# A change to a kernel

A Trainium2 kernel in raw Bass. Each change is traced through the code before it is run; then its result is given, and at the end why.

## The inputs

From the reference program:

~~~python
D_MODEL = 1024
BATCH = 1
SEQ = 512
DEPTH = 1
PLE_DIM = 256
D_MIX = D_MODEL
W_GRP = D_MIX // 4
N_HEADS_GRP = 4
HEAD_DIM = W_GRP // N_HEADS_GRP
GMLP_CHUNK = 128
RGLRU_CONV = 4
RGLRU_C = 8.0
HGRN_CHUNK = 64
POOL_WINDOWS = (2, 4, 8, 16)
D_FF = 2816
FFN_CONV = 3
EPS = 1e-6
COLS_A = 2 * W_GRP
COLS_B = 2 * W_GRP
COLS_C = 4 * W_GRP
COLS_D = W_GRP
OFF_B = COLS_A
OFF_C = OFF_B + COLS_B
OFF_D = OFF_C + COLS_C
D_PROJ = OFF_D + COLS_D
DEPTH_2 = 2
HEAD_DIM_2 = 64
ATTN_Q_HEADS = 8
ATTN_KV_HEADS = 2
ATTN_GROUP = ATTN_Q_HEADS // ATTN_KV_HEADS
ATTN_WIDTH = ATTN_Q_HEADS * HEAD_DIM_2
ATTN_KV_WIDTH = ATTN_KV_HEADS * HEAD_DIM_2
WINDOW = 128
ATTN_BLOCK = 128
RWKV_HEADS = 8
RWKV_WIDTH = RWKV_HEADS * HEAD_DIM_2
DECAY_LORA = 64
ICLR_LORA = 64
GATE_LORA = 128
RWKV_SIZES = (RWKV_WIDTH, RWKV_WIDTH, RWKV_WIDTH, DECAY_LORA, ICLR_LORA, GATE_LORA)
RWKV_COLS = sum(RWKV_SIZES)
RWKV_LN_EPS = 64e-5
RET_HEADS = 8
RET_WIDTH = RET_HEADS * HEAD_DIM_2
RET_CHUNK = 128
def setup_inputs(seed=0):
    out = dict(first_inputs(seed))
    for name, value in second_inputs(seed + 1).items():
        if name != "x":
            out[name + "_2"] = value
    return out
def setup_inputs(seed=0):
    import zlib
    import numpy as np
    out = dict(_drawn_inputs(seed))
    spreads = {}
    factors = {'a_ln_g': 8.0,
     'a_ln_b': 7.787,
     'b_ba': 8.0,
     'b_bx': 8.0,
     'c_norm_g': 5.286,
     'norm2_g': 2.71,
     'norm3_g': 26.327,
     'attn_q_norm_g_2': 8.0,
     'attn_k_norm_g_2': 8.0,
     'attn_sinks_2': 147.906,
     'rwkv_w2_2': 8.0,
     'rwkv_a0_2': 3.614,
     'rwkv_k_k_2': 7.183,
     'rwkv_k_a_2': 5.912,
     'rwkv_lnx_g_2': 6.065,
     'rwkv_lnx_b_2': 5.984,
     'norm2_g_2': 2.706}
    for name, (base, spread) in spreads.items():
        noise = np.random.default_rng([zlib.crc32(name.encode()), seed]).standard_normal(out[name].shape)
        drawn = base * np.exp(spread * noise) if base else spread * noise
        out[name] = jnp.asarray(drawn.astype(out[name].dtype))
    for name, factor in factors.items():
        out[name] = (out[name] * factor).astype(out[name].dtype)
    return out
~~~

## The kernel

This version passes the check below. Parts that the changes do not touch are left out, as marked.

~~~python
from contextlib import ExitStack
import numpy as np
import concourse.bass as bass
from concourse import mybir
F32, F32R, U32 = mybir.dt.float32, mybir.dt.float32r, mybir.dt.uint32
ACT, ALU = mybir.ActivationFunctionType, mybir.AluOpType
AX = mybir.AxisListType
P = 128
T = 512
NT = T // P
D = 1024
DC = D // P
LAYERS = 2
HD = 64
CH = 64
FFC = 2816 // P
# ... lines 17 to 58 left out
    lev = [(i[:, None] // (2 * m) == i[None, :] // (2 * m)) & (i[:, None] % (2 * m) < m) & (i[None, :] % (2 * m) >= m)
           for m in (1, 2, 4, 8, 16, 32, 64)]
# ... lines 61 to 76 left out
RWKV = [("w2", (4, P)), ("a2", (4, P)), ("g2", (4, P)), ("rwmask", (2 * CH,)), ("lev", (6, CH)),
# ... lines 78 to 80 left out
def build(nc, dram, out):
    ctx = ExitStack()
    with ctx:
# ... lines 84 to 99 left out
        K = {}
# ... lines 101 to 126 left out
        z_rw, rw_at = place("z_rw", (14, T))
        z_rt, rt_at = place("z_rt", (16, T))
# ... lines 129 to 161 left out
        rstd_fin, sumsq_fin = z_rt[:, 15, :], z_rt[:, 14, :]
# ... lines 163 to 182 left out
        bank = [ctx.enter_context(nc.psum_tensor(f"bank{s}", [P, T], F32)) for s in range(6)]
# ... lines 184 to 190 left out
        acc_free = [sem(f"acc_free{s}") for s in range(2)]
# ... lines 192 to 199 left out
        s1 = {n: sem("b1_" + n) for n in (
            "z", "vT", "iev", "act1", "vn", "wm", "sv", "conv", "ri", "sig", "la", "ea", "mlt", "scan", "hx", "rh", "hl", "qs", "lv",
            "ex", "qk", "sc", "scev", "sca", "free", "ed", "edx", "kh", "qe", "khT", "khv", "o", "kv", "st", "on", "os", "osq", "pool", "dwy", "sqr",
            "gel", "sil")}
        s2 = {n: sem("rw_" + n) for n in (
            "z", "lora_in", "wa", "sig", "kks", "L", "exp", "nrm_in", "nrm", "rn", "root", "kh", "ops", "tr", "tok",
            "sc", "scev", "g1", "tl", "y", "yi", "g", "xt", "gev", "w", "wev", "au", "auev", "tq", "tev", "qev", "dd", "y0", "st",
            "yo", "gd", "ysq", "yvar", "yroot", "gate", "done")}
# ... lines 208 to 277 left out
        def _(pool):
# ... lines 279 to 328 left out
            top, low, both = slice(0, HD), slice(HD, P), slice(0, P)
# ... lines 330 to 338 left out
            double(A, B, 2, low, 0)
# ... lines 340 to 347 left out
            double(A, B, 8, low, 1)
# ... lines 349 to 358 left out
            with pool.Fori(0, LAYERS) as l:
# ... lines 360 to 362 left out
                for j in range(4):
                    high_part(0, I + 2 * j + 1, DC * P)
                    for lev in range(1, 6):
                        if lev == 3:
                            low_part(0, I + 2 * j + 1, DC * P)
                        elif lev == 4:
                            high_part(1, I + 2 * j + 1, DC * P)
                        elif lev == 5:
# ... lines 371 to 373 left out
                        elif lev > 2:
# ... lines 375 to 382 left out
                    nc.gpsimd.tensor_tensor(x[:, 2 * j:2 * j + 2, :], x[:, 2 * j:2 * j + 2, :],
                                            z_rt[:, 15:16, :].to_broadcast([P, 2, T]), ALU.mult)
# ... lines 385 to 392 left out
        def _(pe):
# ... lines 394 to 396 left out
            def mm(o, a, b, first, last, shared=False):
                return nc.tensor.matmul(o, a, b, start=first, stop=last, skip_group_check=shared)
            def slot(s, I, a, chunks, early=False):
# ... lines 400 to 404 left out
                pe.wait_ge(acc_free[s], I + 1)
# ... lines 406 to 417 left out
            def late(s, I, a, chunks, ready, count, order=None):
                pe.wait_ge(w_split[s], I + 2)
                pe.wait_ge(acc_free[s], I + 1)
# ... lines 421 to 441 left out
            def hid_slots(I, n, count, ahead=0):
# ... lines 443 to 445 left out
                else:
                    pe.wait_ge(w_split[0], I + 2)
                    pe.wait_ge(acc_free[0], I + 1)
# ... lines 449 to 452 left out
                    pe.wait_ge(acc_free[1], I + 1)
# ... lines 454 to 526 left out
            for lev in range(8):
                pe.wait_ge(s1["qk"], lev + 1)
                for half in range(2):
                    if count >= 12:
                        pe.wait_ge(s1["sca"], count - 11)
                    elif count >= 2:
                        pe.wait_ge(s1["scev"], count - 1)
                    elif count == 0:
# ... lines 535 to 545 left out
                if lev == 0:
                    pe.wait_ge(s1["z"], 7)
                    pe.wait_ge(s1["sig"], 1)
# ... lines 549 to 583 left out
                        last = mm(bank[4 + j][p * HD:(p + 1) * HD, n * P:(n + 1) * P], itok[:, n, h * HD:(h + 1) * HD],
                                  att[:, n // 2, p, 2 * (n % 2) + j, :], False, True, True)
                last.then_inc(s1["os"], 1)
            pe.wait_ge(s1["pool"], 1)
            for j in range(2):
                last = mm(bank[2 + j][:], K["dw"][:, j, :], z[:, 12 + j, :], True, True)
            last.then_inc(s1["dwy"], 1)
            slot(0, B1_IN + 3, yy, four)
            for j in range(2):
                pe.wait_ge(s1["osq"], j + 1)
                head_sums(bank[j][:], m1["ta"][:, j, :]).then_inc(s1["on"], 1)
            slot(1, B1_IN + 3, yy, four)
            rest = range(4, DC)
            late(0, B1_IN + X_OUT, yy, rest, y_ready, 4, (2, 3, 0, 1))
            slot(1, B1_IN + X_OUT, yy, rest)
            slots(X_OUT - 1, B1_IN + X_OUT + 1, yy, rest)
            I = feed_forward(B1_IN + 2 * X_OUT, 0, DC, 2, 10)
            late(0, I, xg, full, xg_ready, 2 * DC)
            stats(3)
            slot(1, I, em, range(2))
            with pe.Fori(1, PE_PAIRS) as i:
                slot(0, I + i, xg, full, early=True)
                slot(1, I + i, em, range(2), early=True)
            stats(4)
            with pe.Fori(0, LAYERS) as l:
                I = B1_PAIRS + l * LAYER_PAIRS
                def after(name, j, k, per):
                    pe.wait_ge(s2[name], l * 4 * per + j * per + k)
                    pe.sem_inc(pe_turn, 1)
                def part(s, I, lo, hi):
                    for k in range(lo, hi):
                        if k == 0:
                            pe.wait_ge(w_half[s], I + 1)
                            pe.sem_inc(pe_turn, 1)
                            pe.wait_ge(acc_free[s], I + 1)
                            pe.sem_inc(pe_turn, 1)
                        if k == 2 * DC:
                            pe.wait_ge(w_split[s], I + 2)
                            pe.sem_inc(pe_turn, 1)
                        w, v, c = (w_hi, w_hi, w_lo)[k // DC], (xg_hi, xg_lo, xg_hi)[k // DC], k % DC
                        last = mm(acc[s][:], w[:, s, c * P:(c + 1) * P], v[:, c, :], k == 0, k == 3 * DC - 1, True)
                        if k == 2 * DC - 1:
                            last.then_inc(hi_done[s], 1)
                        if k == 3 * DC - 1:
                            last.then_inc(slot_done[s], 1)
                both = [(0, 0), (1, 1), (0, 1), (1, 0)]
                corners = [(0, 0), (0, 1), (1, 0), (1, 1)]
                half = [slice(0, HD), slice(HD, P)]
                def chunk(n, c):
                    return slice(n * P + c * CH, n * P + (c + 1) * CH)
                def col(n):
                    return slice(n * CH, (n + 1) * CH)
                def other(p, c):
                    return half[c if p == 0 else 1 - c]
                def lora(j):
                    mm(bank[0][:], K["w2"][0:HD, j, :], z_rw[0:HD, 12, :], True, True)
                    mm(bank[5][:], K["a2"][HD:P, j, :], z_rw[HD:P, 12, :], True, True).then_inc(s2["wa"], 1)
                def sums(j, k):
                    if k == 3:
                        after("kks", j, 1, 1)
                        after("nrm_in", j, 1, 1)
                    to, frm, at = bank[k // 2], rw[("sq", "bon")[k // 2]], slice(k % 2 * 2 * P, (k % 2 + 1) * 2 * P)
                    last = head_sums(to[:, at], frm[:, at])
                    if k == 0:
                        last.then_inc(s2["nrm"], 1)
# ... lines 649 to 655 stand in the diff
                    passes = 0
                    def fill(k):
                        nonlocal passes
                        while k:
                            s, lo = passes // 24, passes % 24
                            n = min(k, 24 - lo)
                            part(s % 2, F + s // 2, lo, lo + n)
                            passes, k = passes + n, k - n
# ... lines 664 to 670 stand in the diff
                    for n in range(NT):
                        last = nc.tensor.transpose(bank[5][:, n * P:(n + 1) * P], rw["bon"][:, n * P:(n + 1) * P], K["ident"][:])
                    last.then_inc(s2["tr"], 1)
                    fill(3)
                    if j > 0:
                        after("yroot", j - 1, 1, 1)
                    after("ops", j, 1, 1)
                    for n in range(NT):
                        for p, c in both:
                            last = mm(bank[3 + p][half[c], n * P:(n + 1) * P], rw["eM"][half[p], chunk(n, c)],
                                      rw["AR"][half[p], n, :, half[c]], True, True)
                    last.then_inc(s2["sc"], 1)
                    for n in range(NT):
                        nc.tensor.transpose(bank[1][:, n * P:(n + 1) * P], rw["Dl"][:, n * P:(n + 1) * P], K["ident"][:])
                    after("tok", j, 1, 2)
                    for n in range(NT):
                        for p, c in both:
# ... lines 688 to 695 stand in the diff
                    fill(14)
                    for lev in range(1, 6):
                        after("tl", j, lev, 6)
                        if lev == 1:
                            after("tok", j, 2, 2)
                            after("g1", j, 1, 1)
                        else:
                            after("xt", j, 2 * (lev - 1), 8)
                        for n in range(NT):
                            for p, c in corners:
                                last = mm(bank[1 + p][other(p, c), col(n)], rw["TL"][half[c], lev % 2, p, n, :], X[half[c], p, n, :], True, True)
                        last.then_inc(s2["y"], 2)
                        if lev == 2:
                            fill(3)
                            after("scev", j, 4, 4)
                            for n in range(NT):
                                for p, c in corners:
                                    last = mm(bank[(5, 0)[p]][other(p, c), col(n)],
                                              SCK[half[c], p, n, 0, :], rw["tokV"][half[c], n, half[p]], True, True)
                            last.then_inc(s2["w"], 1)
                        elif lev == 3 and j < 3:
# ... lines 717 to 722 stand in the diff
                        after("yi", j, 2 * lev, 10)
                        for n in range(NT):
                            for p, c in corners:
                                h = other(p, c)
                                last = mm(bank[3 + p][half[c], col(n)], Y[h, p, n, :], G[h, p, n, :], True, True)
                        last.then_inc(s2["g"], 2)
                        fill(4 if lev == 3 and j < 3 else 5)
                    after("wev", j, 1, 1)
                    after("gev", j, 11, 11)
                    for n in range(NT):
                        for p, c in corners:
                            h = other(p, c)
                            last = mm(bank[p][half[c], n * P:(n + 1) * P], G[h, p, n, :],
                                      AW[h, n, p].rearrange("p a b -> p (a b)"), True, True)
                    last.then_inc(s2["au"], 1)
                    fill(4 if j < 3 else 3)
                    after("auev", j, 2, 2)
                    for n in range(NT):
                        for p, c in both:
                            last = mm(bank[c][half[p], n * P:(n + 1) * P], AU[half[c], p, n, 0, :],
                                      SCB[half[c], p, n, 1:3, :].rearrange("p a b -> p (a b)"), True, True)
                    last.then_inc(s2["tq"], 1)
                    for n in range(NT):
                        for p, c in both:
                            mm(bank[2 + c][half[p], col(n)], SCB[half[c], p, n, 2, :], AU[half[c], p, n, 1, :], n == 0, False, True)
                    for n in range(NT):
                        for p, c in both:
# ... lines 750 to 755 stand in the diff
                    for n in range(NT):
                        for p, c in both:
# ... lines 758 to 764 stand in the diff
                        n, c = i // 2, i % 2
                        after("st", j, i, 7)
                        if i < 2 * NT - 1:
                            for p in range(2):
                                last = mm(bank[2 + c][half[p], col(n)], rw["T"][half[p], n, c, :], rw["S"][half[p], i, :], False, True, True)
                            last.then_inc(s2["dd"], 1)
                        for p in range(2):
                            last = mm(bank[4 + c][half[p], col(n)], rw["S"][half[p], i, :], rw["AR"][half[p], n, 1, half[c]], False, True, True)
                        if j < 3 and 1 < i < 6:
                            sums(j + 1, 5 - i)
                        elif i < 2 * NT - 1 and passes < 96:
                            fill(1 if j == 3 else 2 if i == 1 else 96 - passes)
                    assert passes == 96
                    last.then_inc(s2["yo"], 1)
                late(0, I, xg, full, xg_ready, DC * (2 * l + 3))
                stats(2 * l + 5)
                slot(1, I, xg, full)
                with pe.Fori(1, 3) as i:
                    for s in range(2):
                        slot(s, I + i, xg, full)
                pe.wait_ge(s2["lora_in"], l + 1)
                pe.sem_inc(pe_turn, 1)
                pe.wait_ge(layer_in, load_wait * (1 + len(RWKV)) * (l + 1))
                pe.sem_inc(pe_turn, 1)
                lora(0)
                with pe.Fori(3, RW_PAIRS - 1) as i:
                    for s in range(2):
                        slot(s, I + i, xg, full)
                slot(0, I + RW_PAIRS - 1, xg, full)
                for k in range(3, -1, -1):
                    sums(0, k)
                slot(1, I + RW_PAIRS - 1, xg, full)
                I = I + RW_PAIRS
                for j in range(4):
                    rwkv_pair(j)
                I = I + RET_PAIRS
                def query_sums(i):
                    pe.wait_ge(s4["sq"], AT_PAIRS * l + i + 1)
                    pe.sem_inc(pe_turn, 1)
                    for c in range(2 * i, 2 * i + 2):
                        last = head_sums(bank[c][:], an["sq"][:, c, :])
                    last.then_inc(s4["ss"], 1)
                def key_sums():
                    pe.wait_ge(s4["sq"], AT_PAIRS * l + AT_PAIRS)
                    pe.sem_inc(pe_turn, 1)
                    head_sums(bank[4][:], an["sq"][:, 4, :])
                    for n in range(NT):
                        last = nc.tensor.transpose(bank[5][:, n * P:(n + 1) * P], z_at[:, 5, n * P:(n + 1) * P], K["ident"][:])
                    last.then_inc(s4["ss"], 1)
# ... lines 814 to 819 stand in the diff
                slot(0, I + 2, xg, full)
                after("done", 3, 1, 1)
                query_sums(1)
                slot(1, I + 2, xg, full)
                I = I + AT_PAIRS
                pe.wait_ge(s4["root"], AT_PAIRS * l + 1)
                pe.sem_inc(pe_turn, 1)
                pe.wait_ge(s2["done"], l * NT + NT)
                pe.sem_inc(pe_turn, 1)
                pe.wait_ge(retat_in, load_wait * len(RETAT) * (l + 1))
                pe.sem_inc(pe_turn, 1)
                O = I
                def after(sems, name, n, k=1, per=1):
                    pe.wait_ge(sems[name], (l * NT + n) * per + k)
                    pe.sem_inc(pe_turn, 1)
                def rotate(n):
                    after(s3, "rev", n)
                    mm(bank[0][:], K["swap"][:], tile_of(z_rt, 0, 4, n), True, True)
                    mm(bank[1][:], K["swap"][:], tile_of(z_rt, 4, 4, n), True, True).then_inc(s3["sw"], 1)
                def values(n):
                    if n == 0:
                        pe.wait_ge(s4["root"], AT_PAIRS * l + AT_PAIRS)
                        pe.sem_inc(pe_turn, 1)
                    for j in range(4):
                        last = nc.tensor.transpose(bank[5][:, j * P:(j + 1) * P], z_rt[:, 12 + j, n * P:(n + 1) * P], K["ident"][:])
                    last.then_inc(s3["vT"], 1)
                def attend(n):
                    after(s4, "kc", n)
                    for j in range(4):
                        for p in range(2):
                            r = slice(p * HD, (p + 1) * HD)
                            seen = P if n == 0 else 0
                            last = mm(bank[2 * p + j // 2][:, (j % 2) * 2 * P + seen:(j % 2 + 1) * 2 * P], z_at[r, j, n * P:(n + 1) * P],
                                      an["k"][r, j // 2, n * P + seen:(n + 2) * P], True, True)
                    last.then_inc(s4["sc"], 1)
                rotate(0)
                for n in range(NT):
                    F = O + 2 * n
                    if n == 0:
                        part(0, F, 0, 10)
                        key_sums()
                        part(0, F, 10, 24)
                        values(0)
                    else:
                        slot(0, F, xg, full)
                    after(s3, "rot", n)
                    for j in range(4):
                        for p in range(2):
                            r = slice(p * HD, (p + 1) * HD)
                            last = mm(bank[2 + p][:, j * P:(j + 1) * P], rt["kr"][r, j, :], rt["qr"][r, j, :], True, True)
                    if n > 0:
                        after(s3, "root", n - 1)
                    if n < NT - 1:
                        for j in range(4):
                            last = nc.tensor.transpose(bank[4][:, j * P:(j + 1) * P], rt["kr"][:, j, :], K["ident"][:])
                    last.then_inc(s3["sc"], 1)
                    slot(1, F, y1, four)
                    after(s3, "kz", n)
                    after(s3, "vt", n)
                    if n > 0:
                        for j in range(4):
                            js = slice(j * P, (j + 1) * P)
                            mm(bank[0][:, js], rt["R"][:, j, :], rt["qx"][:, j, :], j == 0, False, True)
                    for h in range(8):
                        j, p = h // 2, h % 2
# ... lines 885 to 943 left out
        def _(dve):
            v = nc.vector
            for s in range(2):
                dve.sem_inc(acc_free[s], 1)
            def tt(o, a, b, op=ALU.mult):
                return v.tensor_tensor(o, a, b, op)
# ... lines 950 to 962 left out
            def add_to_x(I0, rounds=None, final=False):
# ... lines 964 to 969 left out
                for j in range(DC):
                    done(j % 2, I0 + j // 2)
                    tt(x[:, j, :], x[:, j, :], acc[j % 2][:], ALU.add).then_inc(acc_free[j % 2], 1)
# ... lines 973 to 982 left out
            def scaled(s, I, dst):
                done(s, I)
                return tt(dst, acc[s][:], rstd[:])
            def hidden(j, gate, val, h=None):
                h = ffn["h"][:] if h is None else h
                tt(h, gate, val)
                dve.drain()
                splitted(hid_hi[:, j, :], hid_lo[:, j, :], h).then_inc(hid_ready, 1)
            def swiglu(I, pre0, rounds):
                for k, n in enumerate(PARTS):
                    with dve.Fori(0, n) as i:
                        scaled(0, I + i, ffn["t"][:]).then_inc(acc_free[0], 1)
                        dve.drain()
                        dve.sem_inc(h_pre, 1)
                        scaled(1, I + i, ffn["sq"][:]).then_inc(acc_free[1], 1)
# ... lines 998 to 1022 left out
            def take(i, s, dst):
                scaled(s, i, dst[:, s, :]).then_inc(acc_free[s], 1)
                if s == 1:
                    dve.drain()
                    dve.sem_inc(s1["z"], 1)
            for s in range(2):
                take(0, s, z[:, 2:4, :])
# ... lines 1030 to 1040 left out
            for k in range(3):
# ... lines 1042 to 1045 left out
                if k == 0:
                    take(1, 0, z[:, 4:6, :])
# ... lines 1048 to 1055 left out
            take(1, 1, z[:, 4:6, :])
# ... lines 1057 to 1078 left out
            for s in range(2):
                take(2, s, zf)
            dve.wait_ge(s1["sig"], 1)
# ... lines 1082 to 1086 left out
            take(3, 0, m1["tg"])
            dve.wait_ge(s1["sil"], 1)
            v.scalar_tensor_tensor(m1["th"][:], zf, 0.0, m1["tf"][:], ALU.min, ALU.subtract)
            take(3, 1, m1["tg"])
# ... lines 1091 to 1134 left out
            def partial(i):
                for s in range(2):
                    done(s, B1_IN + i)
                    tt(x[:, 2 * i + s, :], x[:, 2 * i + s, :], acc[s][:], ALU.add).then_inc(acc_free[s], 1)
            decays(0)
            take(4, 0, z[:, 0:2, :])
# ... lines 1141 to 1154 left out
            take(4, 1, z[:, 0:2, :])
# ... lines 1156 to 1164 left out
            take(5, 0, z[:, 6:8, :])
# ... lines 1166 to 1172 left out
            take(5, 1, z[:, 6:8, :])
# ... lines 1174 to 1185 left out
            take(6, 0, m1["th"])
            dve.wait_ge(s1["qs"], 1)
            for lev in range(7):
# ... lines 1189 to 1195 left out
                if lev == 0:
                    take(6, 1, m1["th"])
                if lev < 5:
                    decays(lev + 2)
                if lev in (1, 2):
# ... lines 1201 to 1204 left out
                    take(7, j, z[:, 10:12, :])
                if lev in (3, 4):
                    take(8, lev - 3, z[:, 12:14, :])
# ... lines 1208 to 1243 left out
            for k, n in enumerate(PARTS):
# ... lines 1245 to 1248 left out
                with dve.Fori(0, n) as i:
                    c = i + sum(PARTS[:k])
                    for s in range(2):
# ... lines 1252 to 1254 left out
                        scaled(s, I + i, pad[:, 2:]).then_inc(acc_free[s], 1)
# ... lines 1256 to 1273 left out
            def embedding_gate(j):
                scaled(0, I + j, ffn["t"][:]).then_inc(acc_free[0], 1)
                dve.drain()
                dve.sem_inc(h_pre, 1)
            def embedding(j):
                dve.wait_ge(h_act, FFC + j + 1)
                done(1, I + j)
                tt(bank[1][:], acc[1][:], ffn["act"][:]).then_inc(acc_free[1], 1)
# ... lines 1282 to 1295 left out
                if j > 0:
                    squares(j - 1, j)
                embedding(j)
            for c in range(2):
                low_half(c, DC + c)
            squares(DC - 1, DC + 2)
            dve.drain()
            dve.sem_inc(sumsq_ready, 1)
            for c in range(2, DC):
                low_half(c, DC + 1 + c)
            dve.wait_ge(root_ready, 4)
            v.tensor_copy(rstd_fin, rstd[:])
            tt(sumsq[:], sumsq_fin, rstd[:])
            dve.drain()
            tt(sumsq[:], sumsq[:], rstd[:])
            dve.drain()
            dve.sem_inc(sumsq_ready, 1)
            vec2 = K["vec2"]
            def pcol(k, n=4):
                return vec2[:, k:k + n]
            with dve.Fori(0, LAYERS) as l:
                I = B1_PAIRS + l * LAYER_PAIRS
                dve.wait_ge(layer_in, load_wait * (1 + len(RWKV)) * (l + 1))
                dve.wait_ge(root_ready, 2 * l + 5)
                tt(rstd[:], rstd[:], rstd_fin)
                dve.drain()
                v.tensor_scalar(rw["stay"][:], pcol(V_MU, 14), -1.0, 1.0, ALU.mult, ALU.add)
                v.scalar_tensor_tensor(rw["centre"][:], K["headones"][:], -1.0 / HD, K["ident"][:], ALU.mult, ALU.add)
                def shifted(i, s, j):
                    h, zj = bank[2 + s], z_rw[:, j, :]
                    scaled(s, I + i, h[:]).then_inc(acc_free[s], 1)
                    dve.drain()
                    v.tensor_scalar(zj, h[:], rw["stay"][:, j:j + 1], None, ALU.mult)
                    dve.drain()
                    v.scalar_tensor_tensor(zj[:, 1:T], h[:, 0:T - 1], pcol(V_MU + j, 1), zj[:, 1:T], ALU.mult, ALU.add)
                    dve.drain()
                def after(name, j, k, per):
                    dve.wait_ge(s2[name], l * 4 * per + j * per + k)
                def say(name, k=1):
                    dve.drain()
                    dve.sem_inc(s2[name], k)
                def in_chunks(ap):
                    return ap.rearrange("p (i t) -> p i t", t=CH)
                kk, sq, kp, ra, Lr, Dl, eM, bon = (rw[k][:] for k in ("kk", "sq", "kp", "a", "Lr", "Dl", "eM", "bon"))
                A_, R_ = rw["AR"][:, :, 0, :], rw["AR"][:, :, 1, :]
                def decays(j, step):
                    zr, zk = z_rw[:, j, :], z_rw[:, 4 + j, :]
                    if step == 1:
                        after("sig", j, 1, 1)
                        dve.sem_inc(dve_turn, 1)
                        v.tensor_tensor_scan(Lr, K["reset64"][:], eM, 0.0, ALU.mult, ALU.add)
                        dve.drain()
                    elif step == 2:
                        tt(eM, Lr, eM, ALU.subtract)
                        v.tensor_scalar(rw["end"][:], in_chunks(Lr)[:, :, CH - 1], -DECAY, None, ALU.mult)
                        say("L")
                    elif step == 4:
                        after("sig", j, 1, 1)
                        dve.sem_inc(dve_turn, 1)
                        v.tensor_scalar(kp, ra, -1.0, pcol(V_KA + j, 1), ALU.add, ALU.mult)
                        dve.drain()
                    elif step == 5:
                        v.scalar_tensor_tensor(kp, kp, 1.0, zk, ALU.add, ALU.mult)
                        dve.drain()
                    elif step == 6:
# ... lines 1361 to 1366 stand in the diff
                    v.scalar_tensor_tensor(zk, zk, pcol(V_LNG + j, 1), Lr, ALU.mult, ALU.mult)
# ... lines 1368 to 1375 stand in the diff
                    dve.drain()
                def low(j):
                    tt(y1_lo[:, j, :], z_rw[:, 4 + j, :], bits(y1_hi[:, j, :]), ALU.subtract)
                    say("done")
                def norms(j):
                    after("nrm", j, 1, 1)
                    dve.sem_inc(dve_turn, 1)
                    v.tensor_scalar(bank[0][:], bank[0][:], 1e-24, None, ALU.max)
                    say("rn")
                def keys_hat(j):
                    zr, zv = z_rw[:, j, :], z_rw[:, 8 + j, :]
                    after("exp", j, 1, 1)
                    tt(bon, kp, Dl)
                    v.tensor_copy(rw["pc"][:], R_.rearrange("p n (c t) -> p n c t", c=2)[:, :, :, CH - 1])
                    dve.drain()
                    tt(R_, r3(zr, NT), R_)
                    tt(kp, kp, eM)
                    dve.drain()
                    tt(zr, bank[1][:], zv)
# ... lines 1395 to 1400 stand in the diff
                        scaled(s, F + k, z_rt[:, 4 * j + 2 * k + s, :]).then_inc(acc_free[s], 1)
                    def key_scores(p):
                        tt(rw["SCK"][:, p].rearrange("p n s t -> p n (s t)"), r3(bank[(5, 0)[p]][:], NT), mid(K["rwmask"][:], NT))
                        say("scev")
                    if j > 0:
                        keys_hat(j)
                    v.scalar_tensor_tensor(A_, r3(kk, NT), -1.0, A_, ALU.mult, ALU.mult)
                    tt(ra, ra, kk)
                    dve.drain()
                    tt(Dl, ra, Dl)
# ... lines 1411 to 1417 stand in the diff
                        say("scev")
                    raw = [r3(bank[3 + p][:], NT)[:, :, 0:CH] for p in range(2)]
                    for p in range(2):
                        tt(raw[p], raw[p], mid(K["lev"][:, 0, :], NT))
                    dve.drain()
                    first = [rw["G"][:, 0].rearrange("p n t -> p (n t)"), rw["AU"][:].rearrange("p h n s t -> p (h n s t)")[:, 0:NT * CH]]
                    for p in range(2):
                        tt(r3(first[p], NT), raw[p], mid(K["ident64"][:], NT), ALU.add)
                    dve.drain()
                    for p in range(2):
                        v.transpose(rw["X"][:, p].rearrange("p n t -> p (n t)"), first[p])
                    say("g1")
                    take(0, 0)
                    for lev in range(1, 6):
                        after("y", j, 2 * lev, 10)
                        for p in range(2):
                            tt(rw["Y"][:, p], r3(bank[1 + p][:, 0:T // 2], NT), mid(K["ident64"][:], NT), ALU.add)
                        say("yi", 2)
                        if lev == 1:
                            after("sc", j, 2, 2)
# ... lines 1438 to 1446 stand in the diff
                        if lev < 5:
                            after("g", j, 2 * lev, 10)
                            dve.sem_inc(dve_turn, 1)
                            for p in range(2):
                                v.transpose(rw["X"][:, p].rearrange("p n t -> p (n t)"), bank[3 + p][:, 0:T // 2])
# ... lines 1452 to 1459 stand in the diff
                    v.tensor_copy(rw["AU"][:, 1].rearrange("p n s t -> p (n s t)"), bank[1][:])
                    say("auev")
                    if j < 3:
                        for step in (2, 5, 6):
                            decays(j + 1, step)
                    after("dd", j, 1, 7)
                    v.tensor_copy(rw["S"][:, 1, :], bank[2][:, 0:HD])
                    say("st")
                    after("tev", j, 1, 1)
                    for c in range(2):
                        rc = rw["AR"][:, :, 1, c * CH:(c + 1) * CH]
                        tt(rc, rc, r3(bank[c][:], NT)[:, :, 0:HD], ALU.add)
                    say("qev")
                    for i in range(1, 2 * NT - 1):
                        n, c = i // 2, i % 2
                        after("dd", j, i + 1, 7)
                        dve.sem_inc(dve_turn, 1)
# ... lines 1477 to 1487 stand in the diff
                        if i == RW_PAIRS - 1 and s == 1:
                            norms(0)
                            keys_hat(0)
                        shifted(i, s, rw_order[2 * i + s])
                    if i == 0:
                        dve.sem_inc(s2["z"], 1)
                    if i == 2:
                        dve.sem_inc(s2["z"], 1)
                    if i == 3:
                        for step in range(1, 3):
                            decays(0, step)
                    if i == 4:
                        for step in range(4, 7):
                            decays(0, step)
                I = I + RW_PAIRS
                for j in range(4):
                    rwkv_pair(j)
                I = I + RET_PAIRS
                def normalise_queries(i):
                    dve.wait_ge(s4["root"], AT_PAIRS * l + i + 1)
                    for c in (2 * i, 2 * i + 1):
                        v.scalar_tensor_tensor(z_at[:, c, :], z_at[:, c, :], pcol(V_GQ, 1), an["rs"][:, c, :], ALU.mult, ALU.mult)
                for i in range(AT_PAIRS):
                    for s in range(2):
                        scaled(s, I + i, z_at[:, 2 * i + s, :]).then_inc(acc_free[s], 1)
                    if i == 0:
                        gated(3)
                        high(3)
                        low(3)
                    dve.drain()
                    for c in (2 * i, 2 * i + 1):
                        if c < 5:
                            tt(an["sq"][:, c, :], z_at[:, c, :], z_at[:, c, :])
                    dve.drain()
                    dve.sem_inc(s4["sq"], 1)
                    if i > 0:
                        normalise_queries(i - 1)
                I = I + AT_PAIRS
                def gate(i, first):
                    scaled(0, first + i, ffn["t"][:]).then_inc(acc_free[0], 1)
                    dve.drain()
                    dve.sem_inc(o_gate, 1)
                def branch(i, first, dst):
                    dve.wait_ge(o_sig, l * O_PAIRS + i + 1)
                    done(1, first + i)
                    tt(dst, acc[1][:], ffn["act"][:]).then_inc(acc_free[1], 1)
                    dve.drain()
                O = I
                dve.wait_ge(retat_in, load_wait * len(RETAT) * (l + 1))
                ms(rt["R"][:])
                dve.drain()
                dve.sem_inc(s3["z"], 1)
                def after(sems, name, n, k=1, per=1):
                    dve.wait_ge(sems[name], (l * NT + n) * per + k)
                def say(sems, name):
                    dve.drain()
                    dve.sem_inc(sems[name], 1)
                def rotated(n):
                    ns = slice(n * P, (n + 1) * P)
                    cosn, sinn = mid(K["cos"][:, ns], 4), mid(K["sin"][:, ns], 4)
                    tt(rt["t1"][:], tile_of(z_rt, 0, 4, n), cosn)
                    after(s3, "sw", n)
                    tt(rt["t2"][:], r3(bank[0][:], 4), sinn)
                    dve.drain()
                    tt(rt["qr"][:], rt["t1"][:], rt["t2"][:], ALU.add)
                    dve.drain()
                    tt(rt["t1"][:], tile_of(z_rt, 4, 4, n), cosn)
# ... lines 1555 to 1561 left out
                for n in range(NT):
                    gate(2 * n, O)
# ... lines 1564 to 1588 left out
                    gate(2 * n + 1, O)
# ... lines 1590 to 1606 left out
                for n in range(NT):
# ... lines 1608 to 1615 left out
                    for p in range(2):
# ... lines 1617 to 1628 left out
                        if n == 0 and p == 0:
                            gate(DC, O)
                    if n > 0:
                        gate(DC + 2 * n, O)
# ... lines 1633 to 1644 left out
                    gate(DC + 2 * n + 1, O)
                    add_branch(1)
                attended(NT - 1)
                with dve.Fori(0, DC) as j:
                    gate(2 * DC + j, O)
# ... lines 1650 to 1662 left out
        def _(act):
# ... lines 1664 to 1722 left out
            last.then_inc(s1["sig"], 1)
# ... lines 1724 to 1834 left out
            with act.Fori(0, LAYERS) as l:
# ... lines 1836 to 1839 left out
                fn(z_rw[0:HD, 12, :], z_rw[0:HD, 12, :], ACT.Tanh)
                fn(z_rw[:, 13, :], z_rw[:, 13, :], ACT.Sigmoid).then_inc(s2["lora_in"], 1)
                vec2 = K["vec2"]
                def after(name, j, k, per):
                    act.wait_ge(s2[name], l * 4 * per + j * per + k)
                    act.sem_inc(act_turn, 1)
                def vcol(k):
                    return vec2[:, k:k + 1]
                def sigmoids(j):
                    after("wa", j, 1, 1)
                    fn(rw["eM"][:], bank[0][:], ACT.Sigmoid, bias=vcol(V_W0 + j))
                    fn(rw["a"][:], bank[5][:], ACT.Sigmoid, bias=vcol(V_A0 + j)).then_inc(s2["sig"], 1)
                def keys(j):
                    fn(rw["kk"][:], z_rw[:, 4 + j, :], ACT.Identity, scale=vcol(V_KK + j))
                    fn(rw["sq"][:], z_rw[:, 4 + j, :], ACT.Square, scale=vcol(V_KK + j)).then_inc(s2["kks"], 1)
# ... lines 1855 to 1871 left out
                def read_out(j):
                    after("yo", j, 1, 1)
                    y = z_rw[:, 4 + j, :].rearrange("p (n c t) -> p n c t", n=NT, c=2)
                    for c in range(2):
                        fn(y[:, :, c, :], r3(bank[4 + c][:, 0:T // 2], NT), ACT.Copy)
                def spread(j):
                    act.drain()
                    fn(rw["Lr"][:], z_rw[:, 4 + j, :], ACT.Square).then_inc(s2["ysq"], 1)
                    after("yvar", j, 1, 1)
                    rsqrt(rw["Lr"][:], bank[3][:], HD, 1).then_inc(s2["yroot"], 1)
                def rwkv_pair(j):
# ... lines 1883 to 1903 left out
                    for lev in range(1, 6):
# ... lines 1905 to 1912 left out
                        if lev == 2:
# ... lines 1914 to 1916 left out
                            last.then_inc(s2["wev"], 1)
                        elif lev == 3 and j < 3:
# ... lines 1919 to 1960 left out
                def after(sems, name, n, k=1, per=1):
                    act.wait_ge(sems[name], (l * NT + n) * per + k)
                    act.sem_inc(act_turn, 1)
                for n in range(NT):
# ... lines 1965 to 1968 left out
                    fn(rt["gs"][:], tile_of(z_rt, 8, 4, n), ACT.Silu).then_inc(s3["silu"], 1)
# ... lines 1970 to 2034 left out
def lay_out(a):
# ... lines 2036 to 2047 left out
    both = [c for j in range(FFC) for c in (j, FFC + j)]
# ... lines 2049 to 2070 left out
    for l in range(LAYERS):
        w = {k[:-2]: v[l] for k, v in a.items() if k.endswith("_2")}
        s = slots(w["w_in"]).reshape(-1, P, DC * P)
        def take(order):
            return s[np.asarray(order)].reshape(-1, 2, P, DC * P)
        keep("w2_rw", take([18, 19, 6, 10, 14, 7, 11, 15, 8, 12, 16, 9, 13, 17]))
        keep("w2_ret", take([*range(20, 28), *range(32, 36), *range(28, 32)]))
        keep("w2_at", take(range(0, 6)))
# ... lines 2079 to 2082 left out
        gate, up = slots(w["w_ffn_gate"]).reshape(FFC, P, DC * P), slots(w["w_ffn_up"]).reshape(FFC, P, DC * P)
        pairs, at = np.stack([gate, up], 1), 0
# ... lines 2085 to 2095 left out
        keep("g2", w["rwkv_g2"].reshape(P, 4, P))
# ... lines 2097 to 2111 left out
~~~

## The check

Each version is built for the chip and then run in the instruction-level simulator with its race detector on. The run must end, and the outputs must be finite and agree with the reference within bounds. A version can fail by a data race, a semaphore race, a deadlock, NaN or inf, wrong values, a read of memory that it has not written, or a refusal by the build. The simulator fills memory that was never written with NaN and refuses most reads of bytes that still belong to an earlier tile. The race detector takes semaphore waits and drains, with what follows from them, as order. Queue order serves between TensorE's matmuls and transposes, except in the row-tile case below; on another engine it does not order a compute instruction's write after an earlier compute instruction's read, whatever the distance. It also counts as data races, when nothing orders them, two engines on one PSUM bank and 32-partition quadrant, reads included; two matmuls from different row tiles of one tiling mode into one bank and quadrant; and two Pool instructions in which different Q7 cores both read or both write the same 16 partitions, the cores being counted from each operand's start partition. A wait on an engine's compute instruction covers its earlier compute instructions. Most reads of SBUF or PSUM bytes last written under another tensor's name are refused, padding included.

## Change 1, to the kernel above

~~~diff
--- before.py
+++ after.py
@@ -649,7 +649,8 @@
                 def variance(j):
                     after("ysq", j, 1, 1)
                     head_sums(bank[3][:], rw["Lr"][:]).then_inc(s2["yvar"], 1)
-                    mm(bank[2][:], K["g2"][:, j, :], z_rw[:, 13, :], True, True).then_inc(s2["gate"], 1)
+                def output_gate(j):
+                    mm(bank[5][:], K["g2"][:, j, :], z_rw[:, 13, :], True, True).then_inc(s2["gate"], 1)
                 def rwkv_pair(j):
                     F = I + 2 * j
                     G, X, Y, AU, AW, SCB, SCK = (rw[k] for k in ("G", "X", "Y", "AU", "AW", "SCB", "SCK"))
@@ -664,7 +665,7 @@
                     fill(14)
                     if j > 0:
                         variance(j - 1)
-                    fill(7)
+                    fill(7 if j == 0 else 9)
                     after("kh", j, 1, 1)
                     for n in range(NT):
                         mm(bank[0][:, n * P:(n + 1) * P], z_rw[:, 8 + j, n * P:(n + 1) * P], rw["centre"][:], True, True)
@@ -688,8 +689,6 @@
                             last = mm(bank[(5, 0)[p]][half[c], n * P:(n + 1) * P], rw["kp"][half[p], chunk(n, c)],
                                       rw["AR"][half[p], n, :, half[c]], True, True)
                     last.then_inc(s2["sc"], 1)
-                    if j > 0:
-                        after("gd", j - 1, 1, 1)
                     for n in range(NT):
                         last = nc.tensor.transpose(bank[2][:, n * P:(n + 1) * P], rw["AR"][:, n, 0, :], K["ident"][:])
                     last.then_inc(s2["tr"], 1)
@@ -717,6 +716,13 @@
                             fill(4)
                             after("wev", j, 1, 1)
                             lora(j + 1)
+                        elif lev == 4 and j > 0:
+                            if j < 3:
+                                after("sig", j + 1, 1, 1)
+                            else:
+                                after("wev", j, 1, 1)
+                            output_gate(j - 1)
+                            fill(2)
                         else:
                             fill(5)
                         after("gev", j, 2 * lev - 1, 11)
@@ -750,6 +756,9 @@
                             last = mm(bank[2 + c][half[p], col(n)], rw["tokK"][half[c], n, half[p]], rw["tokV"][half[c], n, half[p]],
                                       False, True, True)
                     last.then_inc(s2["dd"], 1)
+                    fill(2 if j < 3 else 1)
+                    if j > 0:
+                        after("gd", j - 1, 1, 1)
                     for n in range(NT):
                         for p, c in both:
                             mm(bank[4 + c][half[p], col(n)], AU[half[c], p, n, 1, :], SCB[half[c], p, n, 1, :], n == 0, False, True)
@@ -758,7 +767,7 @@
                             last = mm(bank[4 + c][half[p], col(n)], rw["tokV"][half[c], n, half[p]], SCK[half[c], p, n, 1, :],
                                       False, False, True)
                     last.then_inc(s2["y0"], 1)
-                    fill(3 if j < 3 else 2)
+                    fill(2 if j == 0 else 1)
                     after("qev", j, 1, 1)
                     after("y0", j, 1, 1)
                     for i in range(1, 2 * NT):
@@ -814,6 +823,7 @@
                 slot(0, I, xg, full)
                 slot(1, I, xg, full)
                 variance(3)
+                output_gate(3)
                 slot(0, I + 1, xg, full)
                 slot(1, I + 1, xg, full)
                 query_sums(0)
@@ -1361,6 +1371,9 @@
                         v.scalar_tensor_tensor(bon, zr, pcol(V_RK + j, 1), kp, ALU.mult, ALU.mult)
                         say("nrm_in")
                 def gated(j):
+                    scaled_output(j)
+                    gate_output(j)
+                def scaled_output(j):
                     zk = z_rw[:, 4 + j, :]
                     after("yroot", j, 1, 1)
                     dve.sem_inc(dve_turn, 1)
@@ -1368,8 +1381,10 @@
                     dve.drain()
                     v.scalar_tensor_tensor(zk, zk, pcol(V_LNB + j, 1), z_rw[:, j, :], ALU.add, ALU.add)
                     dve.drain()
+                def gate_output(j):
+                    zk = z_rw[:, 4 + j, :]
                     after("gate", j, 1, 1)
-                    tt(zk, zk, bank[2][:])
+                    tt(zk, zk, bank[5][:])
                     say("gd")
                 def high(j):
                     v.tensor_copy(y1_hi[:, j, :], z_rw[:, 4 + j, :])
@@ -1395,6 +1410,8 @@
                     after("root", j, 1, 1)
                     tt(kk, kk, bank[0][:])
                     say("kh")
+                def last_take(j):
+                    scaled(1, I + 2 * j + 1, z_rt[:, 4 * j + 3, :]).then_inc(acc_free[1], 1)
                 def rwkv_pair(j):
                     F = I + 2 * j
                     def take(s, k):
@@ -1411,7 +1428,8 @@
                     tt(eM, ra, eM)
                     say("ops")
                     if j > 0:
-                        gated(j - 1)
+                        last_take(j - 1)
+                        scaled_output(j - 1)
                     after("sc", j, 1, 2)
                     for p in range(2):
                         tt(rw["SCB"][:, p, :, 0:2, :].rearrange("p n s t -> p n (s t)"), r3(bank[3 + p][:], NT), mid(K["rwmask"][:], NT))
@@ -1438,9 +1456,9 @@
                             key_scores(0)
                         elif lev == 2:
                             take(1, 0)
-                        elif lev == 4 and j > 0:
-                            low(j - 1)
                         elif lev == 5:
+                            if j > 0:
+                                gate_output(j - 1)
                             take(0, 1)
                             if j < 3:
                                 decays(j + 1, 1)
@@ -1452,8 +1470,6 @@
                             say("xt", 2)
                         if lev == 1:
                             key_scores(1)
-                        elif lev == 3 and j > 0:
-                            high(j - 1)
                         elif lev == 4 and j < 3:
                             decays(j + 1, 4)
                     after("au", j, 1, 1)
@@ -1477,11 +1493,15 @@
                         v.scalar_tensor_tensor(rw["S"][:, i + 1, :], rw["S"][:, i, :], rw["pc"][:, n, c:c + 1],
                                                bank[2 + c][:, n * HD:(n + 1) * HD], ALU.mult, ALU.add)
                         say("st")
+                        if j > 0 and i == 2:
+                            high(j - 1)
+                        elif j > 0 and i == 4:
+                            low(j - 1)
                     if j < 3:
                         norms(j + 1)
-                    if j == 3:
+                    else:
                         after("tl", j, 6, 6)
-                    take(1, 1)
+                        last_take(j)
                 rw_order = (12, 13, 0, 4, 8, 1, 5, 9, 2, 6, 10, 3, 7, 11)
                 for i in range(RW_PAIRS):
                     for s in range(2):
~~~

### Trace

1. Hunks in order.
 - `variance` loses its gate matmul. A new `output_gate(j)` writes bank 5 instead of bank 2 and increments `gate`.
 - Fill 7 becomes 9 for j > 0.
 - The `gd` wait before the `rw["AR"]` transposes into bank 2 goes.
 - PE level 4, j > 0: waits `sig` (j+1) or `wev` (j), then `output_gate(j-1)`, `fill(2)`.
 - After `dd`: a new fill, then the `gd` wait for j > 0. The fill after `y0` changes.
 - `output_gate(3)` is placed after `variance(3)`.
 - DVE `gated` splits into `scaled_output` and `gate_output` (bank 5).
 - `last_take(j)` drains acc[1] into `z_rt[:, 4j+3]`. For j < 3 it runs in the next pair, after `say("ops")`.
 - `gate_output(j-1)` moves to level 5; `high` and `low` move to the state loop at i == 2 and i == 4.

2. Does `assert passes == 96` still hold?
 - j = 0: 14+7+3 = 24, +14 = 38. Levels 10, 8, 8, 10, 10 give 84. Then 4, 2, 2 give 92; i = 1 gives 94; i = 6 gives 96.
 - j = 1, 2: 14+9+3 = 26, +14 = 40. Levels 10, 8, 8, 2+5, 10 give 83. Then 4, 2, 1 give 90; i = 1 gives 92; i = 6 fills 96−92 = 4.
 - j = 3: 40, then levels 10, 8, 10, 7, 10 give 85. Then 3, 1, 1 give 90, and i = 1..6 add one each: 96.
 All three meet the assert.

3. Does the late `last_take` lock PE and DVE? For j > 0 passes 24 and 25 now fall in `fill(3)`, after `tr` and before `after("ops", j, 1, 1)`. Pass 24 is k == 0 on slot 1 and waits for `acc_free[1]`, which `last_take(j-1)` supplies. DVE reaches that call after `say("ops")`. Its earlier work is `keys_hat(j)` and the `A_`, `ra`, `Dl`, `eM` products, and none of the printed lines there wait for PE work issued after this fill. The wait inside `scaled` is for the previous pair's last pass, already issued. The accumulator side closes. Pass 24 also needs `w_half[1]` for F; whichever engine splits that weight is left out, so only an unseen ordering could matter there.

4. The other slot borders, j = 1.
 - Pass 48 falls in the last fill of level 1 (45 to 50). It needs `take(0, 0)`, which DVE runs right after `say("g1")`; PE has already passed its `g1` wait.
 - Pass 64 falls at the end of level 3 (62 to 66) and needs `w_split[0]`. The old j = 3 count was 56, 61, 66, so pass 64 met that level already.
 - Pass 72 falls at the end of level 4 (68 to 73) and needs `take(1, 0)` from DVE level 2.
 - Pass 88 falls in the new fill after `dd` (87 to 89), where the old j = 3 needed it even earlier.
 `take(0, 1)` at DVE level 5 needs passes up to 71: 73 at j = 1 and 75 at j = 3 are issued by the end of PE level 4. No cycle follows from these counts.

5. Is bank 5 free at level 4? Its earlier users in pair j are the `bon` transposes (`tok` 1 precedes the next write), the key scores (`scev` 4 is awaited at level 2), the level-2 products (`wev`) and, for j < 3, `lora(j + 1)` at level 3. The sigmoid of `rw["a"]` reads bank 5 and is the instruction that increments `sig`, so `after("sig", j + 1, 1, 1)` covers that read. At j = 3 no `lora` runs and `after("wev", j, 1, 1)` covers the ACT read. Both branches are covered.

6. Is bank 5 kept until DVE reads it? After level 4, PE writes banks 1, 2 (`y`), 3, 4 (`g`), 0, 1 (`au`, `tq`) and 2, 3 (`dd`). The next bank 5 write is `bank[4 + c]` with c = 1, and the moved `after("gd", j - 1, 1, 1)` stands immediately before it. The semaphore is incremented after `gate_output` and a drain. The Trainium skill's PSUM page makes bank and quadrant the unit to guard, and this wait guards the whole bank.

7. Can the new gate waits form a circle? PE level 4 issues `y`, waits for `sig`, then issues the gate matmul; DVE reads at level 5. The sigmoid's wait `wa` is met by level 3. The old DVE already needed `sig` in `decays(j + 1, 4)` at level 4. The remaining ACT lines are left out, but printed level-3 waits precede PE level 4. `gd` needs DVE level 5 only, ahead of `dd`. No circle appears.

8. Did the removed `gd` wait guard more than the gate in bank 2? Before the transposes, bank 2 was last read by the DVE state updates of pair j−1. PE waits at i = 7 for `after("st", j, 7, 7)`; one initial increment plus six loop increments make seven, so every such read is over. Bank 2 therefore needs no `gd` there.

9. DVE hazards. `scaled_output` ends with a drain, so `gate_output` reads settled `zk`. Lr, read in `scaled_output`, is rewritten by `decays(j + 1, 1)` at level 5 after many drains. `high` follows the drain in `say("gd")`, and `low` follows the drain that ends `high`. `done` keeps its order 0, 1, 2, 3. The state loop includes i = 2 and 4, so both run.

10. `last_take` indices: `I + 2 * j + 1` equals F + 1, and `4 * j + 3` equals the old `4 * j + 2 * 1 + 1`. At j = 3 it writes `z_rt[:, 15]`, which Pool reads as a factor for x; the `tl` wait stays in the `else`. For j < 3 rows 3, 7, 11 are written, not the rows behind `rstd_fin` or `sumsq_fin`.

11. Tail: `variance(3)` waits for `ysq`, after ACT's reads of banks 4 and 5, so `output_gate(3)` finds bank 5 free. `gated(3)` runs both halves in order. `key_sums` transposes into bank 5 only after `after("done", 3, 1, 1)`. Operands stay full `[P, T]` fp32 tiles that VectorE may read from PSUM.

12. Weighing: no fault follows from the printed lines. The riskiest new access is the bank 5 gate write at level 4, closed by `sig`/`wev` before it and by `gd` before `y0`. The remaining doubt is a hidden weight-split order behind pass 24. The forecast is that the version passes.

Verdict before the run: it passes the check (chance of passing: 80 in 100).

### Result

The version passed the check. It also gave the right result on a Trainium2 chip.

## Why change 1 passed

A near version failed with a data race:

~~~text
PsumBankConflict: PSUM bank conflict (core 0): PE WRITE(bank5) and the earlier Activation READ(bank5) both use PSUM bank 7, partitions 0-31, and nothing orders them: the earlier instruction is Activation instruction #384 and engine PE is only synchronized with Activation instructions through #383.
Prior Instruction I-12607 : ACT Activation out=[dt.float32@rw_AW_127_set+64:[[1024, 128], [256, 4], [1, 64]]] in=[dt.float32@bank5_set:[[512, 128], [1, 256]], 0, 1, 0] func=ActivationFunctionType.Copy 
[cut]
~~~

From that version to this one:

~~~diff
--- before.py
+++ after.py
@@ -720,4 +720,6 @@
                             if j < 3:
                                 after("sig", j + 1, 1, 1)
+                            else:
+                                after("wev", j, 1, 1)
                             output_gate(j - 1)
                             fill(2)
~~~

The risky place is bank 5 at level 4, where `output_gate(j - 1)` now writes the whole bank through `mm(bank[5][:], ...)`. Before that, ACT reads bank 5 in the same pair.

For j < 3, `lora(j + 1)` comes later and also writes bank 5. Its last ACT reader is the sigmoid into `rw["a"]`, which itself increments `sig`, so `after("sig", j + 1, 1, 1)` covers it.

At j = 3 no `lora` runs. The last reader is then ACT's copy of the level-2 products, signalled by `wev`, and only the `else` branch with `after("wev", j, 1, 1)` orders it. The later `wev` wait after level 5 comes too late for this write.

The near version lacks exactly that `else`. Its message names a PE write of bank5 against an Activation Copy from bank5 into `rw_AW`, instruction #384, with PE synchronized only through #383. That is the `wev` reader, and the pair is j = 3, since the added `else` runs in no other pair and the version with it passed.

At the other end, `gate_output(j - 1)` reads the bank at DVE level 5, and `after("gd", j - 1, 1, 1)` stands before the next write, `bank[4 + c]`.

The deciding rule is the check's: two engines on one bank and quadrant need an order. The Trainium skill's PSUM page says such an overlap also raises an error on the chip.

The trace in hindsight. Step 5 decided it: it listed bank 5's readers before level 4 and gave each branch its wait, the j = 3 `wev` wait among them, which is the line the near version lacked. Step 6 closed the far end with `gd`.

A recount agrees with step 2: 96 passes for j = 0, for j = 1 and 2, and for j = 3.

Steps 3 and 7 rested partly on left-out lines, the weight split and ACT's work. The pass settles that no deadlock came from them in the simulator, and the chip run ended with the right result.

To carry over. When a matmul is moved into another PSUM bank, list that bank's last reader on every branch of the loop, and check that the matmul's engine waits for it even where an intervening producer, here `lora`, is skipped.
